# A change to a kernel

A Trainium2 kernel in raw Bass. Each change is traced through the code before it is run; then its result is given, and at the end why.

## The inputs

From the reference program:

~~~python
D_MODEL = 1024
BATCH = 1
SEQ = 256
DEPTH = 2
CHUNK = 64
Q_BLOCK = 128
EPS = 1e-6
NEG_INF = -1e30
GM_WIDTH = 512
GM_GROUPS = 4
GM_CH = GM_WIDTH // GM_GROUPS
GM_SPAN = 128
MLA_HEADS = 4
MLA_Q_RANK = 256
MLA_KV_RANK = 128
MLA_NOPE = 128
MLA_ROPE = 64
MLA_V = 128
ROPE_THETA = 10000.0
DIFF_HEADS = 4
DIFF_HEAD = 64
DIFF_V = 2 * DIFF_HEAD
REL_BUCKETS = 32
REL_MAX_DIST = 128
N_BRANCH = 3
BRANCH_WIDTH = 512
FFN_DENSE = 2816
N_EXPERTS = 8
TOP_K = 2
FFN_EXPERT = 3584
N_DENSE = (DEPTH + 1) // 2
N_MOE = DEPTH // 2
A_COLS = 2 * GM_WIDTH
C_Q_COLS = DIFF_HEADS * 2 * DIFF_HEAD
C_K_COLS = DIFF_HEADS * 2 * DIFF_HEAD
C_V_COLS = DIFF_HEADS * DIFF_V
IN_SIZES = (A_COLS, MLA_Q_RANK, MLA_KV_RANK, MLA_ROPE, C_Q_COLS, C_K_COLS, C_V_COLS)
IN_SPLITS = tuple(int(v) for v in np.cumsum(IN_SIZES)[:-1])
IN_WIDTH = int(sum(IN_SIZES))
kernel_name = 'hybrid_gmlp_mla_diffattn_moe_encoder'
~~~

The reference program's inputs, by name, type and shape:

~~~text
x: float32 [1, 256, 1024]
g_mix: float32 [2, 1024]
w_in: float32 [2, 1024, 3008]
gm_ln_g: float32 [2, 512]
gm_ln_b: float32 [2, 512]
gm_w_s: float32 [2, 4, 128, 128]
gm_b_s: float32 [2, 4, 128]
mla_g_cq: float32 [2, 256]
mla_g_ckv: float32 [2, 128]
mla_w_uq: float32 [2, 256, 768]
mla_w_ukv: float32 [2, 128, 1024]
diff_lq1: float32 [2, 64]
diff_lk1: float32 [2, 64]
diff_lq2: float32 [2, 64]
diff_lk2: float32 [2, 64]
diff_g_sub: float32 [2, 128]
rel_bias: float32 [32, 4]
w_gate: float32 [2, 3, 1024, 1024]
b_gate: float32 [2, 3, 1024]
w_branch: float32 [2, 3, 512, 1024]
w_o: float32 [2, 1024, 1024]
g_ffn: float32 [2, 1024]
ffn_w1: float32 [1, 1024, 2816]
ffn_w3: float32 [1, 1024, 2816]
ffn_w2: float32 [1, 2816, 1024]
moe_router: float32 [1, 1024, 8]
moe_w1: float32 [1, 8, 1024, 3584]
moe_w3: float32 [1, 8, 1024, 3584]
moe_w2: float32 [1, 8, 3584, 1024]
g_final: float32 [1024]
~~~

## The kernel

This version passes the check below. Parts that the changes do not touch are left out, as marked.

~~~python
import math
from contextlib import ExitStack
import concourse.bass as bass
from concourse import mybir
F32 = mybir.dt.float32
F32R = mybir.dt.float32r
I32 = mybir.dt.int32
ALU = mybir.AluOpType
ACT = mybir.ActivationFunctionType
AX = mybir.AxisListType
P = 128
TOKENS, D, DEPTH = 256, 1024, 2
NB = TOKENS // P
KD = D // P
# ... lines 15 to 17 left out
HEADS = 4
GM = 512
QR, KVR, NOPE, ROPE, VD = 256, 128, 128, 64, 128
HD = 64
QC = NOPE + ROPE
CW = QR + KVR + ROPE
FD, FE, NE = 2816, 3584, 8
# ... lines 25 to 28 left out
SLOT = P
EXTRA = 2 * TOKENS // (SLOT + 1)
SLOTS = NE + EXTRA
# ... lines 32 to 37 stand in the diff
    return min(PAIR, FE - PAIR * p)
def pair_units(p):
    return pair_width(p) // 256
ORDER = [(p, m, q) for p, m in ((0, 0), (0, 1), (1, 0), (1, 1), (0, 2), (2, 0), (2, 1), (1, 2), (3, 0), (3, 1), (2, 2), (3, 2))
         for q in range(pair_units(p))]
UNITS = len(ORDER)
assert UNITS == 42 and pair_width(PAIRS - 1) == 512
def unit_end(p, m):
    return max(n for n, (p2, m2, _) in enumerate(ORDER) if (p2, m2) == (p, m))
TURNS = [10, 10, 19, 19, 31, 31, 37]
TAKEN = [14, 14, 23, 23, 35, 35, 40]
GATHERED = 31
HE_TAKEN = [39, 40]
GATES_TURNED = 27
HE = 2 * PAIRS - 1
RING, EHI, EHI_WORK = 14, 4, 3
EARLY = 2
HI_OF = [n % 4 if n < 36 else (n - 36) % 3 for n in range(UNITS)]
# ... lines 56 to 63 left out
R_FFN = R_MIX + DEPTH * KD
# ... lines 65 to 68 left out
ROWS = R_BS + DEPTH * 4
G_ROUTE = R_FFN + KD
T_ID = 0
T_TRI = T_ID + P
T_IOTA = T_TRI + P
T_LOW = T_IOTA + SLOT
T_THR = T_LOW + NE * NE
T_EID = T_THR + NM
# ... lines 77 to 80 left out
T_W = T_SIN + NB * ROPE // 2
MIX_UNITS = 34
G_DQ, G_DK, G_C, G_DV, G_V, G_U = range(6)
G_GATES = [6, 7, 8, 9, 10, 13]
G_BRS = [11, 12, 14, 15, 16, 17]
# ... lines 86 to 88 left out
RAW, HI = 4, 3
# ... lines 90 to 95 left out
    first = sum(1 if i in G_BRS else 2 for i in range(g))
# ... lines 97 to 109 left out
USES = (
# ... lines 111 to 114 left out
    at = [k for k, _ in USES].index(key)
# ... lines 116 to 119 left out
def encoder(nc, ins, out):
    ctx = ExitStack()
    with ctx:
        arena_bytes = 212480
        base = -(-nc.sbuf_base // 512) * 512
        ctx.enter_context(nc.sbuf_tensor("arena", [P, arena_bytes // 4], F32))
        def at(name, offset, shape, dtype=F32):
            size = 4
            for n in shape[1:]:
                size *= n
            assert offset + size <= arena_bytes, name
            return nc.alloc_sbuf_tensor_at(name, shape, dtype, offset=base + offset)
        place = [0]
        def keep(name, shape, dtype=F32):
            size = 4
            for n in shape[1:]:
                size *= n
            t = at(name, place[0], shape, dtype)
            place[0] += -(-size // 32) * 32
            return t
        X = keep("X", [P, NB, D])
        over_xn = place[0]
# ... lines 142 to 146 left out
        over_mask = place[0]
        bmask = keep("bmask", [P, HEADS, SCORE])
        mmask = keep("mmask", [P, SCORE])
        tab = keep("tab", [P, T_W])
        pcol = keep("pcol", [P, ROWS])
# ... lines 152 to 165 left out
        work = place[0]
        def w(name, offset, shape, dtype=F32):
# ... lines 168 to 184 left out
        zeros = w("zeros", o, [P, D])
# ... lines 186 to 234 left out
        E_GATES, E_MERGED = 7, 3
# ... lines 236 to 239 left out
        eraw = [w(f"eraw{i}", a, [P, 2048]) for i, a in enumerate(at_unit)]
# ... lines 241 to 246 left out
        GT = w("GT", o + 10240, [SLOT, NB, P])
        o += 11264
        ysb = at("ysb", over_h + 8192, [SLOT, D])
# ... lines 250 to 255 stand in the diff
        lgT = keep("lgT", [NE, TOKENS])
        lg = keep("lg", [P, NB, NE])
        pair = keep("pair", [P, NB, NE * NE])
        pair2 = keep("pair2", [P, NB, NE * NE])
# ... lines 260 to 266 left out
        qS = keep("qS", [P, NB, SLOTS + 1])
        gS = keep("gS", [P, NB, SLOTS + 1])
        need = keep("need", [P, NM])
        idx = keep("idx", [P, NM])
        mm = keep("mm", [P, NM, NM])
        pick = keep("pick", [P, EXTRA, NM])
# ... lines 273 to 280 stand in the diff
        ealo = keep("ealo", [P, 8, SLOT], F32R)
        mark = keep("mark", [P, 1])
        counts = keep("counts", [P, NE])
        shift = keep("shift", [P, NE])
        row0 = keep("row0", [P, NE])
        over = keep("over", [P, NB, NE])
        placed = keep("placed", [P, NB, NE])
        mine_t = keep("mine_t", [P, 4, NB, NE])
        is_last = keep("is_last", [P, SLOTS])
# ... lines 290 to 293 left out
        big = [ctx.enter_context(nc.psum_tensor(f"big{i}", [P, 2, 512], F32)) for i in range(2)]
        small = ctx.enter_context(nc.psum_tensor("small", [P, 4, 512], F32))
        def sem(name):
            return ctx.enter_context(nc.semaphore(name))
# ... lines 298 to 377 left out
        counts_read = sem("counts_read")
# ... lines 379 to 386 left out
        routed = sem("routed")
        eraw_in = [sem(f"eraw_in{i}") for i in range(RING)]
        ehi_ready = sem("ehi_ready")
        elo_ready = sem("elo_ready")
        eunit_done = sem("eunit_done")
        g_ready = sem("g_ready")
        zero_ready = sem("zero_ready")
        zeroed = sem("zeroed")
        rows_ready = sem("rows_ready")
# ... lines 396 to 401 stand in the diff
        early_added = sem("early_added")
        gg_ready = sem("gg_ready")
        gather_done = sem("gather_done")
        he_ready = sem("he_ready")
        sil_done = sem("sil_done")
        act_done = sem("act_done")
        ahi_ready = sem("ahi_ready")
        alo_ready = sem("alo_ready")
        hid_turned = sem("hid_turned")
        hehi_ready = sem("hehi_ready")
        gt_done = sem("gt_done")
        gt_ready = sem("gt_ready")
        y_ready = sem("y_ready")
        y_first = sem("y_first")
# ... lines 416 to 419 left out
        skew = nc.dram_tensor("skew", [P, HEADS * (2 * TOKENS - 1)], F32, kind="Internal")
# ... lines 421 to 427 stand in the diff
            j = group_units(g).index(u)
            if g < 6:
                c0 = (DQ0, DK0, C0, DV0, V0, U0)[g]
                cols = CW if g == G_C else 512
                src = w_in[l, 512 * j:512 * j + 512, c0:c0 + cols]
            elif g in G_GATES:
                n, half = divmod(G_GATES.index(g), 2)
                src = w_gate[l, n, 512 * j:512 * j + 512, 512 * half:512 * half + 512]
            elif g in G_BRS:
                n, half = divmod(G_BRS.index(g), 2)
                src = w_branch[l, n, :, 512 * half:512 * half + 512]
# ... lines 439 to 461 left out
        def unit_view(t, n):
            p, m, _ = ORDER[n]
            return t[:, :].rearrange("p (k n) -> p k n", n=pair_width(p) if m < 2 else D)
        def hidden_tiles(p):
# ... lines 466 to 471 stand in the diff
            hi, lo = hidden_tiles(p)
            return hi[:, part, :], lo[:, part, :]
        def turn_bank(t):
            return 3 if t % 2 or t == HE - 1 else 2
# ... lines 476 to 479 left out
        def bc(ap, axis, shape):
            return ap.unsqueeze(axis).to_broadcast(shape)
        block = ctx.enter_context(nc.Block())
        @block.sync
        def _(sp):
# ... lines 485 to 507 left out
            def load_expert(s, e, first=False):
                for n in range(UNITS):
                    if not first or n >= RING:
                        sp.wait_ge(eunit_done, UNITS * s + (n - RING + 1))
                    elif n == 0:
                        sp.wait_ge(merged_ready, 4 * DEPTH)
                    elif n == E_GATES:
                        sp.wait_ge(freed[3], nth_use((DEPTH - 1, "MT3"))[1])
                    elif n == E_GATES + E_MERGED:
# ... lines 517 to 530 stand in the diff
            sp.wait_ge(out_done, 16 * 2 * NB)
        @block.gpsimd
        def _(pool):
# ... lines 534 to 568 left out
            for b, (c, keys) in enumerate(((0, P), (P, TOKENS))):
                src = bass.AP(skew, TOKENS - 1 - b * P, [[skew_row - 1, P], [width, HEADS], [1, keys]])
                pool.dma_start(bmask[:, :, c:c + keys], src).then_inc(bias_in, 16)
            gate_bias(0)
            pool.wait_ge(x_ready, 4)
            pool.memset(zeros[:, :], 0.0).then_inc(zero_ready, 1)
            pool.wait_ge(zero_ready, 1)
            for s in range(SLOTS + 1):
                pool.wait_ge(unit_done, MIX_UNITS + 6 + 3 * s // 2)
                pool.dma_start(xs_all[SLOT * s:SLOT * s + SLOT, :], zeros[:, :]).then_inc(zeroed, 16)
# ... lines 579 to 585 stand in the diff
            pool.wait_ge(freed[3], nth_use((DEPTH - 1, "MT3"))[1])
            row = ins["g_final"].rearrange("(a d) -> a d", a=1).to_broadcast([P, D])
# ... lines 588 to 591 left out
            for c in range(2):
                for b in range(NB):
                    pool.indirect_dma_start(xs_all[:, :], bass.IndirectOffsetOnAxis(ap=rowi[:, c, b:b + 1], axis=0),
# ... lines 595 to 606 stand in the diff
                slot_in(s + 1)
# ... lines 608 to 614 stand in the diff
            for i in range(2 * NB):
                c, b = divmod(i, NB)
                if i:
                    pool.wait_ge(early_added, i)
                pool.indirect_dma_start(ysb[:, :], None, y_all[:, :],
                                        bass.IndirectOffsetOnAxis(ap=rowi[:, c, b:b + 1], axis=0)).then_inc(early_in, 16)
                pool.wait_ge(early_in, 16 * (i + 1))
                pool.tensor_scalar(ysb[:, :], ysb[:, :], chosen[:, 2 + c, b:b + 1], None, ALU.mult).then_inc(early_scaled, 1)
                pool.wait_ge(early_scaled, i + 1)
                pool.tensor_tensor(X[:, b, :], X[:, b, :], ysb[:, :], ALU.add).then_inc(early_added, 1)
# ... lines 625 to 633 left out
        def first_place(k):
            t = (small[:, 3, :], small[:, 2, :], small[:, 1, :], big[1][:, 0, :])[k // 2]
# ... lines 636 to 641 stand in the diff
        def _(act):
            split = [0]
            def split_to(n):
                while split[0] <= min(n, NU - 1):
                    u = split[0]
                    _, kt, cols = units[u]
                    act.wait_ge(raw_in[u % RAW], 16 * (u // RAW + 1))
                    if u >= HI:
                        act.wait_ge(unit_done, u - HI + 1)
# ... lines 651 to 830 left out
            def gathered(s, i):
                act.wait_ge(gather_done, 2 * (s - 1) + i + 1)
                for k in range(4):
                    c = G_ROUTE + 4 * i + k
                    a = act.activation(hehi[:, 4 * i + k, :], gather_place(i, k), ACT.Copy, scale=pcol[:, c:c + 1])
                a.then_inc(hehi_ready, 1)
            def outputs(s, last_one=False):
                if last_one:
                    act.wait_ge(y_first, s + 1)
                    act.activation(ysb[:, 0:512], small[0:SLOT, 0, :], ACT.Copy).then_inc(y_half, 1)
                act.wait_ge(eunit_done, UNITS * s + UNITS)
                if last_one:
                    act.activation(ysb[:, 512:1024], small[0:SLOT, 1, :], ACT.Copy).then_inc(y_half, 1)
# ... lines 844 to 850 stand in the diff
                for n in range(UNITS):
                    if first and n == EHI - 1:
# ... lines 853 to 863 left out
                    if n == 3 and not first:
                        act.wait_ge(y_out, 16 * s)
                        outputs(s - 1)
                    for p in range(PAIRS):
# ... lines 868 to 874 stand in the diff
                        if n == TAKEN[t]:
                            if first and t == HE - 1:
                                act.wait_ge(scattered, 16 * 2 * NB)
                            turned(s, t)
                    if n == GATES_TURNED + 2 and first:
# ... lines 880 to 886 stand in the diff
            unit_hi(0, 0)
            act.activation(warm[:, 3:4], eps[:, :], ACT.Sqrt)
# ... lines 889 to 904 left out
            act.activation(nsd[:, 3, :], nvar[:, 3, :], ACT.Sqrt, scale=1.0 / D, bias=eps[:, :]).then_inc(sd_ready, 1)
# ... lines 906 to 908 left out
            for b in range(NB):
                act.activation(xn[:, b, :], X[:, b, :], ACT.Copy, scale=nrs[:, 3, b:b + 1]).then_inc(xn_ready[b], 1)
            for k in range(KD):
                act.wait_ge(first_gather, k // 2 + 1)
                a = act.activation(hehi[:, k, :], first_place(k), ACT.Copy, scale=pcol[:, G_ROUTE + k:G_ROUTE + k + 1])
# ... lines 914 to 922 stand in the diff
            act.activation(warm[:, 4:5], eps[:, :], ACT.Sqrt)
# ... lines 924 to 941 left out
        def _(dve):
            steps = [0]
            def own(ins):
                steps[0] += 1
                ins.then_inc(dve_step, 1)
                dve.wait_ge(dve_step, steps[0])
# ... lines 948 to 1014 left out
            def diff_scores(l, j):
                for i in range(4 * j, 4 * j + 4):
                    bank = wait_filled(l, f"D{i}")
# ... lines 1018 to 1021 left out
                dve.wait_ge(freed[3], nth_use((l, f"D{4 * j + 3}"))[1])
                m = st[:, 10 + j, :].rearrange("p (i b) -> p i b", b=2)
# ... lines 1024 to 1030 stand in the diff
                n, half = divmod(i, 2)
                dve.wait_ge(unit_done, group_end(l, G_GATES[i]))
# ... lines 1033 to 1037 left out
            def mixer(l):
# ... lines 1039 to 1237 left out
                split_to(u0 + MIX_UNITS)
                if l:
# ... lines 1240 to 1245 stand in the diff
                    else:
                        dve.wait_ge(unit_done, group_end(l, g))
                    part = X[:, b, 512 * (g - G_O):512 * (g - G_O) + 512]
                    dve.tensor_tensor(part, part, big[g % 2][:, b, :], ALU.add).then_inc(x_ready, 1)
# ... lines 1250 to 1329 left out
            places = small[:, 1, 0:NB * NE].rearrange("p (b e) -> p b e", b=NB)
            own(dve.scalar_tensor_tensor(pos[:, :, :], places, 1.0, sel[:, :, :], ALU.add, ALU.mult))
            own(dve.tensor_scalar(qS[:, :, 0:NE], pos[:, :, :], -1.0, None, ALU.add))
            iota = tab[:, T_IOTA:T_IOTA + SLOT]
            def picked():
                for b in range(NB):
# ... lines 1336 to 1342 stand in the diff
                own(dve.tensor_reduce(in_last[:, :, :], of_last[:, :, :, :], AX.X, ALU.add))
                for b in range(NB):
                    i = dve.tensor_scalar(Gg[:, b, :], iota, in_last[:, 0, b:b + 1], in_last[:, 1, b:b + 1],
# ... lines 1346 to 1352 stand in the diff
                                                 hehi[:, 4 * i + k, :].bitcast(F32), ALU.mult, ALU.subtract)
                d.then_inc(he_ready, 1)
            def gate_values():
# ... lines 1356 to 1358 left out
                own(dve.tensor_reduce(lsum[:, :], ex[:, :, :], AX.X, ALU.add))
                own(dve.reciprocal(lrec[:, :], lsum[:, :]))
# ... lines 1361 to 1385 stand in the diff
                        i = dve.tensor_tensor(tmp2[:, j, b, :, :], pick[:, :, :], bc(part[:, b, :], 1, [P, EXTRA, NM]), ALU.mult)
# ... lines 1387 to 1399 stand in the diff
                own(dve.tensor_tensor(over[:, :, :], over[:, :, :], placed[:, :, :], ALU.add))
                for c in range(2):
# ... lines 1402 to 1410 left out
            dve.tensor_copy(counts[:, :], small[:, 0, 0:NE]).then_inc(counts_read, 1)
            unit_lo(0, 1)
            for k in range(KD):
                dve.wait_ge(first_hehi, k // 2 + 1)
                d = dve.scalar_tensor_tensor(helo[:, k, :], first_place(k), pcol[:, G_ROUTE + k:G_ROUTE + k + 1],
                                             hehi[:, k, :].bitcast(F32), ALU.mult, ALU.subtract)
# ... lines 1417 to 1423 stand in the diff
            def slot(s, first=False):
                for n in range(UNITS):
                    if not first or n >= EARLY:
                        unit_lo(s, n)
# ... lines 1428 to 1433 stand in the diff
                    if n == 21 and first:
# ... lines 1435 to 1437 left out
                    for p in range(PAIRS):
                        if n == unit_end(p, 1) + 3:
                            dve.wait_ge(eunit_done, UNITS * s + unit_end(p, 1) + 1)
                            dve.wait_ge(sil_done, PAIRS * s + p + 1)
                            cols = slice(0, pair_width(p))
                            dve.tensor_tensor(hid[:, cols], hid[:, cols], flat2(big[1][0:SLOT, :, :])[:, cols],
                                              ALU.mult).then_inc(act_done, 1)
                    for t in range(HE):
# ... lines 1446 to 1456 stand in the diff
                dve.wait_ge(ss_ready, 4 + b + 1)
                dve.tensor_tensor(nvar[:, 4, b:b + 1], nss[:, 4, 0, b:b + 1], nss[:, 4, 1, b:b + 1],
                                  ALU.add).then_inc(var_ready, 1)
            for i in range(4):
# ... lines 1461 to 1463 left out
                dve.tensor_tensor(part, part, big[half][:, b, :], ALU.add).then_inc(spread_added, 1)
# ... lines 1465 to 1476 left out
        def _(pe):
# ... lines 1478 to 1563 left out
            def turn(o, src, n=P):
                return pe.transpose(o, src, ident[0:n, 0:n])
# ... lines 1566 to 1836 left out
            def slot(s, first=False):
                for n in range(UNITS):
                    p, m, q = ORDER[n]
                    tiles = unit_view(ehi[HI_OF[n]], n).shape[1]
                    if first and n < 4:
                        pe.wait_ge(first_he, n + 1)
                    elif not first and n in (0, 2):
                        pe.wait_ge(he_ready, 2 * (s - 1) + 1 + n // 2)
# ... lines 1845 to 1856 stand in the diff
                    xhi, xlo = (hehi, helo) if m < 2 else hidden_tiles(p)
                    first_t, last_t = (0, KD - 1) if m < 2 else (0 if p == 0 else -1, tiles * q + tiles - 1 if n == UNITS - 1 else -1)
                    def high(half, k):
                        t = tiles * q + k
                        cols = slice(512 * half, 512 * half + 512)
                        return with_high(out[0:SLOT, half, :], xhi[:, t, :], xlo[:, t, :], hi[:, k, cols], t == first_t)
                    def low(half, k):
                        t = tiles * q + k
                        cols = slice(512 * half, 512 * half + 512)
                        return with_low(out[0:SLOT, half, :], xhi[:, t, :], lo[:, k, cols], t == last_t)
                    if n == UNITS - 1:
# ... lines 1868 to 1874 stand in the diff
                        continue
# ... lines 1876 to 1882 stand in the diff
                    i.then_inc(eunit_done, 1)
                    if n == GATES_TURNED and first:
                        pe.wait_ge(gg_ready, 1)
                        pe.wait_ge(alo_ready, 4)
# ... lines 1887 to 1889 left out
                    for t in range(HE):
                        if n != TURNS[t]:
                            continue
                        pe.wait_ge(act_done, PAIRS * s + t // 2 + 1)
# ... lines 1894 to 1910 stand in the diff
                    i = pe.matmul(first_place(k), X[:, b, k * P:k * P + P], Gm[:, b, :], start=b == 0, stop=b == NB - 1)
# ... lines 1912 to 1920 stand in the diff
                for half in range(2):
# ... lines 1922 to 1953 left out
COLUMNS = ("g_mix", "g_ffn", "mla_g_cq", "mla_g_ckv", "diff_g_sub", "gm_b_s")
# ... lines 1955 to 1964 left out
    rows = np.concatenate([np.reshape(inputs[name], (-1, P)) for name in COLUMNS])
# ... lines 1966 to 1973 left out
~~~

## The check

Each version is built for the chip and then run in the instruction-level simulator with its race detector on. The run must end, and the outputs must be finite and agree with the reference within bounds. A version can fail by a data race, a semaphore race, a deadlock, NaN or inf, wrong values, a read of memory that it has not written, or a refusal by the build. The simulator fills memory that was never written with NaN and refuses most reads of bytes that still belong to an earlier tile.

## Change 1, to the kernel above

~~~diff
--- before.py
+++ after.py
@@ -32,6 +32,12 @@
 MORE = -(-TOKENS // SLOT) - 1
 NM = NE * MORE
 assert MORE == 1
+LIGHT, CAP = 3, 64
+RANKED = NE - 1
+def slot_row(s):
+    if isinstance(s, int) and s <= LIGHT:
+        return SLOT + CAP * (s - 1) if s else 0
+    return s * SLOT - CAP * LIGHT
 PAIRS = 4
 PAIR = 1024
 def pair_width(p):
@@ -250,6 +256,9 @@
         hid = at("hid", over_h + 12288, [SLOT, PAIR])
         eahi = at("eahi", over_mask, [P, 8, SLOT], F32R)
         xs = xn[:, 0, :]
+        he32 = at("he32", work + 8192 * (RAW + HI + E_GATES + E_MERGED), [P, KD, CAP])
+        ea32 = at("ea32", over_mask, [P, 8, CAP])
+        last32 = at("last32", over_xn + 4096, [P, 4, CAP])
         last_hi = at("last_hi", over_xn + 4096, [P, 4, SLOT], F32R)
         last_lo = at("last_lo", over_xn + 6144, [P, 4, SLOT], F32R)
         place[0] = work + o
@@ -273,8 +282,10 @@
         qm = keep("qm", [P, NB, NE])
         tmp = keep("tmp", [P, EXTRA, NM])
         tmp2 = keep("tmp2", [P, 2, NB, EXTRA, NM])
-        meta = keep("meta", [P, EXTRA + 2])
-        metai = keep("metai", [P, EXTRA + 2], I32)
+        meta = keep("meta", [P, SLOTS + 1])
+        metai = keep("metai", [P, SLOTS + 1], I32)
+        slot_of = keep("slot_of", [P, SLOTS])
+        room = keep("room", [P, NE])
         ones = keep("ones", [P, P])
         gfin = keep("gfin", [P, D])
         place[0] = -(-place[0] // 512) * 512
@@ -396,6 +407,9 @@
         scattered = sem("scattered")
         xs_in = sem("xs_in")
         y_out = sem("y_out")
+        y_left = sem("y_left")
+        light_turned = sem("light_turned")
+        light_taken = sem("light_taken")
         marked = sem("marked")
         early_in = sem("early_in")
         early_scaled = sem("early_scaled")
@@ -421,7 +435,7 @@
         skew_row = HEADS * (2 * TOKENS - 1)
         bias_line = nc.dram_tensor("bias_line", [HEADS, 2 * TOKENS - 1], F32, kind="Internal")
         xs_all = nc.dram_tensor("xs_all", [(SLOTS + 1) * SLOT, D], F32, kind="Internal")
-        y_all = nc.dram_tensor("y_all", [SLOTS * SLOT, D], F32, kind="Internal")
+        y_all = nc.dram_tensor("y_all", [slot_row(SLOTS), D], F32, kind="Internal")
         w_in, w_gate, w_branch, w_o = ins["w_in"], ins["w_gate"], ins["w_branch"], ins["w_o"]
         def mixer_unit(l, u):
             g = next(g for g in range(MIX_GROUPS) if u in group_units(g))
@@ -466,6 +480,10 @@
             if p == PAIRS - 1:
                 return last_hi[:, :, :], last_lo[:, :, :]
             return eahi[:, :, :], ealo[:, :, :]
+        def light_tiles(p):
+            return last32 if p == PAIRS - 1 else ea32
+        def light_width(p):
+            return pair_width(p) // 2
         def turn_tiles(t):
             p, half = divmod(t, 2)
             part = slice(4 * half, 4 * half + 4)
@@ -517,14 +535,11 @@
                         sp.wait_ge(unit_done, NU)
                     sp.dma_start(unit_view(eraw[n % RING], n), expert_unit(e, n)).then_inc(eraw_in[n % RING], 16)
             load_expert(0, 0, first=True)
-            with sp.Fori(1, NE) as s:
-                load_expert(s, s)
             sp.wait_ge(routed, 1)
-            last = sp.value_load(metai[0:1, EXTRA:EXTRA + 1], min_val=NE - 1, max_val=SLOTS - 1)
-            with sp.If(last > NE - 1):
-                with sp.Fori(NE, last + 1) as s:
-                    e = sp.value_load(metai[0:1, bass.ds(s - NE, 1)], min_val=0, max_val=NE - 1)
-                    load_expert(s, e)
+            last = sp.value_load(metai[0:1, SLOTS:SLOTS + 1], min_val=NE - 1, max_val=SLOTS - 1)
+            with sp.Fori(1, last + 1) as s:
+                e = sp.value_load(metai[0:1, bass.ds(s, 1)], min_val=0, max_val=NE - 1)
+                load_expert(s, e)
             for b in range(NB):
                 sp.wait_ge(x_ready, 12 + 2 * b + 2)
                 sp.dma_start(out[0, b * P:(b + 1) * P, 512:1024], xn[:, b, 512:1024]).then_inc(out_done, 16)
@@ -579,7 +594,7 @@
             for s in range(NE - 1, SLOTS):
                 pool.wait_ge(unit_done, MIX_UNITS + 6 + 3 * (s + SLOTS + 2 - NE) // 2)
                 done = y_out if s == NE - 1 else zeroed
-                pool.dma_start(y_all[SLOT * s:SLOT * s + SLOT, :], zeros[:, :]).then_inc(done, 16)
+                pool.dma_start(y_all[slot_row(s):slot_row(s) + SLOT, :], zeros[:, :]).then_inc(done, 16)
             pool.wait_ge(x_ready, 8)
             middle_weights(1)
             gate_bias(1)
@@ -595,12 +610,12 @@
                                             xn[:, b, :], None).then_inc(scattered, 16)
             pool.wait_ge(scattered, 16 * 2 * NB)
             def slot_in(s):
-                pool.dma_start(xs, xs_all[bass.ds(SLOT * s, SLOT), :]).then_inc(xs_in, 16)
+                pool.dma_start(xs, xs_all[bass.ds(slot_row(s), SLOT), :]).then_inc(xs_in, 16)
             slot_in(1)
             pool.tensor_tensor(mark[:, :], eps[:, :], eps[:, :], ALU.add).then_inc(marked, 1)
             pool.wait_ge(routed, 1)
-            last = pool.value_load(metai[0:1, EXTRA:EXTRA + 1], min_val=NE - 1, max_val=SLOTS - 1)
-            with pool.Fori(1, last + 1) as s:
+            last = pool.value_load(metai[0:1, SLOTS:SLOTS + 1], min_val=NE - 1, max_val=SLOTS - 1)
+            def result_waited(s):
                 pool.wait_ge(marked, 2 * s - 1)
                 pool.wait_ge(he_ready, 2 * s)
                 pool.tensor_tensor(mark[:, :], eps[:, :], eps[:, :], ALU.add).then_inc(marked, 1)
@@ -608,7 +623,18 @@
                 pool.wait_ge(marked, 2 * s)
                 pool.wait_ge(y_ready, s)
                 pool.tensor_tensor(mark[:, :], eps[:, :], eps[:, :], ALU.add).then_inc(marked, 1)
-                pool.dma_start(y_all[bass.ds(SLOT * (s - 1), SLOT), :], ysb[:, :]).then_inc(y_out, 16)
+            for s in range(1, LIGHT + 2):
+                result_waited(s)
+                if s == 1:
+                    pool.dma_start(y_all[0:SLOT, :], ysb[:, :]).then_inc(y_out, 16)
+                    continue
+                rows = slice(slot_row(s - 1), slot_row(s - 1) + CAP)
+                pool.dma_start(y_all[rows, 0:512], ysb[0:CAP, 0:512]).then_inc(y_left, 16)
+                pool.wait_ge(y_left, 16 * (s - 1))
+                pool.dma_start(y_all[rows, 512:1024], ysb[CAP:P, 0:512]).then_inc(y_out, 16)
+            with pool.Fori(LIGHT + 2, last + 1) as s:
+                result_waited(s)
+                pool.dma_start(y_all[bass.ds(slot_row(s - 1), SLOT), :], ysb[:, :]).then_inc(y_out, 16)
             pool.wait_ge(marked, 2 * last + 1)
             pool.wait_ge(y_out, 16 * (last + 1))
             pool.tensor_tensor(mark[:, :], eps[:, :], eps[:, :], ALU.add).then_inc(marked, 1)
@@ -636,6 +662,8 @@
             return t[:, SLOT * (k % 2):SLOT * (k % 2) + SLOT]
         def gather_place(i, k):
             return big[i][:, 1, SLOT * k:SLOT * k + SLOT]
+        def wide(s):
+            return 0 if isinstance(s, int) and s == 0 else s - LIGHT
         def flat2(ap):
             return ap.rearrange("p a n -> p (a n)")
         @block.scalar
@@ -844,7 +872,7 @@
                     return
                 act.activation(ysb[:, :], flat2(small[0:SLOT, 0:2, :]), ACT.Copy).then_inc(y_ready, 1)
             def turned(s, t):
-                act.wait_ge(hid_turned, HE * s + t + 1)
+                act.wait_ge(hid_turned, HE * wide(s) + t + 1)
                 hi, _ = turn_tiles(t)
                 act.activation(hi.rearrange("p a n -> p (a n)"), small[:, turn_bank(t), :], ACT.Copy).then_inc(ahi_ready, 1)
             def slot(s, first=False):
@@ -868,7 +896,7 @@
                         if n == unit_end(p, 0) + 4:
                             act.wait_ge(eunit_done, UNITS * s + unit_end(p, 0) + 1)
                             if p:
-                                act.wait_ge(hid_turned, HE * s + 2 * p)
+                                act.wait_ge(hid_turned, HE * wide(s) + 2 * p)
                             act.activation(hid[:, 0:pair_width(p)], flat2(big[0][0:SLOT, :, :])[:, 0:pair_width(p)],
                                            ACT.Silu).then_inc(sil_done, 1)
                     for t in range(HE):
@@ -880,7 +908,32 @@
                         act.wait_ge(gt_done, 1)
                         act.activation(GT[:, :, :].rearrange("j b t -> j (b t)"), small[0:SLOT, 2, 0:NB * P],
                                        ACT.Copy).then_inc(gt_ready, 1)
-                    if n in HE_TAKEN:
+                    if n in HE_TAKEN and not first:
+                        act.wait_ge(eunit_done, UNITS * s + unit_end(PAIRS - 1, 1) + 1)
+                        gathered(s + 1, HE_TAKEN.index(n))
+            def light_slot(s):
+                for n in range(UNITS):
+                    if n == 3:
+                        act.wait_ge(y_out, 16 * s)
+                        if s == 1:
+                            outputs(0)
+                        else:
+                            act.wait_ge(eunit_done, UNITS * s)
+                            act.activation(ysb[:, 0:512], small[:, 0, :], ACT.Copy).then_inc(y_ready, 1)
+                    for p in range(PAIRS):
+                        if n == unit_end(p, 0):
+                            act.wait_ge(eunit_done, UNITS * s + n + 1)
+                            if p:
+                                act.wait_ge(light_turned, PAIRS * (s - 1) + p)
+                            act.activation(hid[:, 0:light_width(p)], big[0][:, 0, 0:light_width(p)],
+                                           ACT.Silu).then_inc(sil_done, 1)
+                        if n == TURNS[2 * p]:
+                            act.wait_ge(light_turned, PAIRS * (s - 1) + p + 1)
+                            tiles = light_width(p) // P
+                            src = small[:, turn_bank(2 * p), 0:2 * tiles * CAP].rearrange("p (j h t) -> p j h t", j=tiles, h=2)
+                            dst = light_tiles(p)[:, 0:2 * tiles, :].rearrange("p (h j) t -> p j h t", h=2)
+                            act.activation(dst, src, ACT.Copy).then_inc(light_taken, 1)
+                    if n in HE_TAKEN and s == LIGHT:
                         act.wait_ge(eunit_done, UNITS * s + unit_end(PAIRS - 1, 1) + 1)
                         gathered(s + 1, HE_TAKEN.index(n))
             act.wait_ge(unit_done, NU - 3)
@@ -914,9 +967,11 @@
                 if k % 2:
                     a.then_inc(first_hehi, 1)
             slot(0, first=True)
+            for s in range(1, LIGHT + 1):
+                light_slot(s)
             act.wait_ge(routed, 1)
-            last = act.value_load(metai[0:1, EXTRA:EXTRA + 1], min_val=NE - 1, max_val=SLOTS - 1)
-            with act.Fori(1, last + 1) as s:
+            last = act.value_load(metai[0:1, SLOTS:SLOTS + 1], min_val=NE - 1, max_val=SLOTS - 1)
+            with act.Fori(LIGHT + 1, last + 1) as s:
                 slot(s)
             act.wait_ge(early_added, 2 * NB)
             outputs(last, last_one=True)
@@ -1024,7 +1079,7 @@
                 negated_max(sd[:, 4 * j:4 * j + 4, :], m[:, :, 0], 0, P)
                 negated_max(sd[:, 4 * j:4 * j + 4, :], m[:, :, 1], P, TOKENS).then_inc(dmax_ready, 1)
             def unit_lo(s, n):
-                dve.wait_ge(ehi_ready, UNITS * s + n + 1)
+                dve.wait_ge(ehi_ready, UNITS * wide(s) + n + 1)
                 dve.tensor_tensor(elo[n % RING][:, :], eraw[n % RING][:, :],
                                   ehi[HI_OF[n]][:, :].bitcast(F32), ALU.subtract).then_inc(elo_ready, 1)
             def gate(l, i):
@@ -1240,6 +1295,10 @@
                     dve.memset(ones[:, :], 1.0)
                     dve.memset(qS[:, :, :], -1.0)
                     dve.memset(gS[:, :, :], 0.0)
+                    dve.memset(meta[:, 0:1], 0.0)
+                    dve.memset(slot_of[:, 0:1], 0.0)
+                    dve.memset(room[:, 0:1], float(SLOT))
+                    dve.tensor_copy(slot_of[:, NE:SLOTS], tab[:, T_IOTA + NE:T_IOTA + SLOTS])
                 def add(b, g):
                     if b == 0:
                         dve.wait_ge(first_block, 4 * l + g - G_O + 1)
@@ -1336,7 +1395,7 @@
                     i = dve.tensor_scalar(Gm[:, b, :], iota, qS[:, b, 0:1], nrs[:, 3, b:b + 1], ALU.is_equal, ALU.mult)
                 i.then_inc(g_ready, 1)
             def gated():
-                own(dve.tensor_scalar(is_last[:, :], iota[:, 0:SLOTS], meta[:, EXTRA:EXTRA + 1], None, ALU.is_equal))
+                own(dve.tensor_scalar(is_last[:, :], slot_of[:, :], meta[:, SLOTS:SLOTS + 1], None, ALU.is_equal))
                 for j, part in enumerate((qS, gS)):
                     i = dve.tensor_tensor(of_last[:, j, :, :], part[:, :, 0:SLOTS], bc(is_last[:, :], 1, [P, NB, SLOTS]), ALU.mult)
                 own(i)
@@ -1346,7 +1405,7 @@
                                           ALU.is_equal, ALU.mult)
                 i.then_inc(gg_ready, 1)
             def gathered(s, i):
-                dve.wait_ge(hehi_ready, 2 * (s - 1) + i + 1)
+                dve.wait_ge(hehi_ready, 2 * (s - 1 - LIGHT) + i + 1)
                 for k in range(4):
                     c = G_ROUTE + 4 * i + k
                     d = dve.scalar_tensor_tensor(helo[:, 4 * i + k, :], gather_place(i, k), pcol[:, c:c + 1],
@@ -1361,25 +1420,39 @@
                 for b in range(NB):
                     i = dve.tensor_scalar(gS[:, b, 0:NE], ex[:, b, :], lrec[:, b:b + 1], None, ALU.mult)
                 own(i)
-            thr = tab[:, T_THR:T_THR + NM].rearrange("p (e r) -> p e r", r=MORE)
-            thr1 = tab[:, T_THR:T_THR + NM]
+            def ranked():
+                dve.wait_ge(counts_read, 1)
+                others = counts[:, 1:NE]
+                shape = [P, RANKED, RANKED]
+                less, even = (t[:, 0, 0:RANKED * RANKED].rearrange("p (e f) -> p e f", e=RANKED) for t in (pair, pair2))
+                before = tab[:, T_LOW:T_LOW + NE * NE].rearrange("p (e f) -> p e f", e=NE)[:, 1:NE, 1:NE]
+                dve.tensor_tensor(less, bc(others, 1, shape), bc(others, 2, shape), ALU.is_lt)
+                own(dve.tensor_tensor(even, bc(others, 1, shape), bc(others, 2, shape), ALU.is_equal))
+                own(dve.tensor_tensor(even, even, before, ALU.mult))
+                own(dve.tensor_tensor(less, less, even, ALU.add))
+                own(dve.tensor_reduce(slot_of[:, 1:NE], less, AX.X, ALU.add))
+                own(dve.tensor_scalar(slot_of[:, 1:NE], slot_of[:, 1:NE], 1.0, None, ALU.add))
+                dve.tensor_scalar(room[:, 1:NE], slot_of[:, 1:NE], float(LIGHT), float(CAP - SLOT), ALU.is_le, ALU.mult)
+                own(dve.tensor_tensor(even, bc(slot_of[:, 1:NE], 1, shape), bc(tab[:, T_IOTA + 1:T_IOTA + NE], 2, shape),
+                                      ALU.is_equal))
+                dve.tensor_scalar(room[:, 1:NE], room[:, 1:NE], float(SLOT), None, ALU.add)
+                own(dve.tensor_tensor(even, even, bc(tab[:, T_EID + 1:T_EID + NE], 1, shape), ALU.mult))
+                own(dve.tensor_reduce(meta[:, 1:NE], even, AX.X, ALU.add))
             def extra_slots():
-                dve.wait_ge(counts_read, 1)
-                own(dve.tensor_tensor(need[:, :].rearrange("p (e r) -> p e r", r=MORE), bc(counts[:, :], 2, [P, NE, MORE]),
-                                      thr, ALU.is_gt))
-                dve.tensor_reduce(meta[:, EXTRA:EXTRA + 1], need[:, :], AX.X, ALU.add)
+                own(dve.tensor_tensor(need[:, :], counts[:, :], room[:, :], ALU.is_gt))
+                dve.tensor_reduce(meta[:, SLOTS:SLOTS + 1], need[:, :], AX.X, ALU.add)
                 own(dve.tensor_tensor(mm[:, :, :], tab[:, T_TRIM:T_TRIM + NM * NM].rearrange("p (m n) -> p m n", n=NM),
                                       bc(need[:, :], 1, [P, NM, NM]), ALU.mult))
-                dve.tensor_scalar(meta[:, EXTRA:EXTRA + 1], meta[:, EXTRA:EXTRA + 1], float(NE - 1), None, ALU.add)
+                dve.tensor_scalar(meta[:, SLOTS:SLOTS + 1], meta[:, SLOTS:SLOTS + 1], float(NE - 1), None, ALU.add)
                 own(dve.tensor_reduce(idx[:, :], mm[:, :, :], AX.X, ALU.add))
                 for i in range(EXTRA):
                     d = dve.scalar_tensor_tensor(pick[:, i, :], idx[:, :], float(i), need[:, :], ALU.is_equal, ALU.mult)
                 own(d)
                 own(dve.tensor_tensor(tmp[:, :, :], pick[:, :, :], bc(tab[:, T_EID:T_EID + NM], 1, [P, EXTRA, NM]), ALU.mult))
-                dve.tensor_reduce(meta[:, 0:EXTRA], tmp[:, :, :], AX.X, ALU.add)
+                dve.tensor_reduce(meta[:, NE:SLOTS], tmp[:, :, :], AX.X, ALU.add)
             def extra_places():
                 for b in range(NB):
-                    i = dve.tensor_tensor(qm[:, b, :], qS[:, b, 0:NE], thr1, ALU.subtract)
+                    i = dve.tensor_tensor(qm[:, b, :], qS[:, b, 0:NE], room[:, :], ALU.subtract)
                 own(i)
                 for j, part in enumerate((qm[:, :, :], gS[:, :, 0:NE])):
                     for b in range(NB):
@@ -1387,13 +1460,15 @@
                 own(i)
                 dve.tensor_reduce(qS[:, :, NE:SLOTS], tmp2[:, 0, :, :, :], AX.X, ALU.add)
                 own(dve.tensor_reduce(gS[:, :, NE:SLOTS], tmp2[:, 1, :, :, :], AX.X, ALU.add))
-                dve.tensor_copy(metai[:, 0:EXTRA + 1], meta[:, 0:EXTRA + 1]).then_inc(routed, 1)
+                dve.tensor_copy(metai[:, :], meta[:, :]).then_inc(routed, 1)
             def destinations():
                 places = qS[:, :, 0:NE]
-                eid = tab[:, T_EID:T_EID + NE]
-                dve.tensor_scalar(row0[:, :], eid, float(SLOT), None, ALU.mult)
-                dve.tensor_scalar(shift[:, :], idx[:, :], float(SLOT), float(SLOT * (NE - 1)), ALU.mult, ALU.add)
-                own(dve.tensor_scalar(over[:, :, :], places, float(SLOT), None, ALU.is_ge))
+                own(dve.tensor_scalar(row0[:, :], slot_of[:, 0:NE], -1.0, float(LIGHT), ALU.add, ALU.min))
+                own(dve.tensor_scalar(row0[:, :], row0[:, :], 0.0, -float(CAP), ALU.max, ALU.mult))
+                own(dve.scalar_tensor_tensor(row0[:, :], slot_of[:, 0:NE], float(SLOT), row0[:, :], ALU.mult, ALU.add))
+                dve.tensor_scalar(shift[:, :], idx[:, :], float(SLOT), float(slot_row(NE)), ALU.mult, ALU.add)
+                own(dve.tensor_tensor(over[:, :, :], places, bc(room[:, :], 1, [P, NB, NE]), ALU.is_ge))
+                own(dve.tensor_tensor(shift[:, :], shift[:, :], room[:, :], ALU.subtract))
                 dve.tensor_tensor(placed[:, :, :], places, bc(row0[:, :], 1, [P, NB, NE]), ALU.add)
                 own(dve.tensor_tensor(shift[:, :], shift[:, :], row0[:, :], ALU.subtract))
                 own(dve.tensor_tensor(over[:, :, :], over[:, :, :], bc(shift[:, :], 1, [P, NB, NE]), ALU.mult))
@@ -1417,7 +1492,7 @@
                 if k % 2:
                     d.then_inc(first_he, 1)
             def turned(s, t):
-                dve.wait_ge(ahi_ready, HE * s + t + 1)
+                dve.wait_ge(ahi_ready, HE * wide(s) + t + 1)
                 hi, lo = turn_tiles(t)
                 dve.tensor_tensor(lo.rearrange("p a n -> p (a n)"), small[:, turn_bank(t), :],
                                   hi.rearrange("p a n -> p (a n)").bitcast(F32), ALU.subtract).then_inc(alo_ready, 1)
@@ -1428,6 +1503,7 @@
                     if n == 7 and first:
                         gate_values()
                     if n == 12 and first:
+                        ranked()
                         extra_slots()
                     if n == 16 and first:
                         destinations()
@@ -1446,11 +1522,32 @@
                         if n == TAKEN[t]:
                             turned(s, t)
                     if n in HE_TAKEN:
-                        gathered(s + 1, HE_TAKEN.index(n))
+                        if first:
+                            light_gathered(s + 1, HE_TAKEN.index(n))
+                        else:
+                            gathered(s + 1, HE_TAKEN.index(n))
+            def light_gathered(s, i):
+                dve.wait_ge(gather_done, 2 * (s - 1) + i + 1)
+                dve.wait_ge(eunit_done, UNITS * (s - 1) + unit_end(PAIRS - 1, 1) + 1)
+                src = big[i][:, 1, 0:4 * CAP].rearrange("p (k t) -> p k t", k=4)
+                gain = pcol[:, G_ROUTE + 4 * i:G_ROUTE + 4 * i + 4]
+                dve.tensor_tensor(he32[:, 4 * i:4 * i + 4, :], src, bc(gain, 2, [P, 4, CAP]), ALU.mult).then_inc(he_ready, 1)
+            def light_slot(s):
+                for n in range(UNITS):
+                    for p in range(PAIRS):
+                        if n == unit_end(p, 1):
+                            dve.wait_ge(eunit_done, UNITS * s + n + 1)
+                            dve.wait_ge(sil_done, PAIRS * s + p + 1)
+                            cols = slice(0, light_width(p))
+                            dve.tensor_tensor(hid[:, cols], hid[:, cols], big[1][:, 0, cols], ALU.mult).then_inc(act_done, 1)
+                    if n in HE_TAKEN:
+                        (gathered if s == LIGHT else light_gathered)(s + 1, HE_TAKEN.index(n))
             slot(0, first=True)
+            for s in range(1, LIGHT + 1):
+                light_slot(s)
             dve.wait_ge(routed, 1)
-            last = dve.value_load(metai[0:1, EXTRA:EXTRA + 1], min_val=NE - 1, max_val=SLOTS - 1)
-            with dve.Fori(1, last + 1) as s:
+            last = dve.value_load(metai[0:1, SLOTS:SLOTS + 1], min_val=NE - 1, max_val=SLOTS - 1)
+            with dve.Fori(LIGHT + 1, last + 1) as s:
                 slot(s)
             dve.wait_ge(early_added, 2 * NB)
             def last_sum(b):
@@ -1845,12 +1942,12 @@
                     if m < 2 and q == 0 and p:
                         pe.wait_ge((sil_done, act_done)[m], PAIRS * s + p)
                     if m == 2:
-                        pe.wait_ge(alo_ready, HE * s + (HE if p == PAIRS - 1 else 2 * p + 1 + q // 2))
+                        pe.wait_ge(alo_ready, HE * wide(s) + (HE if p == PAIRS - 1 else 2 * p + 1 + q // 2))
                         if n == unit_end(0, 2) - 3 and not first:
                             pe.wait_ge(y_ready, s)
                         elif n == unit_end(0, 2) - 3:
                             pe.wait_ge(counts_read, 1)
-                    pe.wait_ge(ehi_ready, UNITS * s + n + 1)
+                    pe.wait_ge(ehi_ready, UNITS * wide(s) + n + 1)
                     hi, lo = unit_view(ehi[HI_OF[n]], n), unit_view(elo[n % RING], n)
                     halves = range(pair_width(p) // 512 if m < 2 else 2)
                     out = big[m] if m < 2 else small
@@ -1868,7 +1965,7 @@
                         for half in halves:
                             for k in range(tiles):
                                 high(half, k)
-                            pe.wait_ge(elo_ready, UNITS * s + n + 1)
+                            pe.wait_ge(elo_ready, UNITS * wide(s) + n + 1)
                             for k in range(tiles):
                                 i = low(half, k)
                             i.then_inc((y_first, eunit_done)[half], 1)
@@ -1876,7 +1973,7 @@
                     for k in range(tiles):
                         for half in halves:
                             high(half, k)
-                    pe.wait_ge(elo_ready, UNITS * s + n + 1)
+                    pe.wait_ge(elo_ready, UNITS * wide(s) + n + 1)
                     for k in range(tiles):
                         for half in halves:
                             i = low(half, k)
@@ -1894,17 +1991,53 @@
                         if t == 4 and first:
                             pe.wait_ge(gt_ready, 1)
                         if t == HE - 1:
-                            pe.wait_ge(alo_ready, HE * s + HE - 1)
+                            pe.wait_ge(alo_ready, HE * wide(s) + HE - 1)
                         for k in range(4):
                             c = 512 * (t % 2) + k * P
                             i = turn(small[:, turn_bank(t), SLOT * k:SLOT * k + SLOT], hid[:, c:c + P], SLOT)
                         i.then_inc(hid_turned, 1)
                     if n == GATHERED:
-                        pe.wait_ge(xs_in, 16 * (s + 1))
-                        for j in range(2):
-                            for k in range(4):
-                                i = turn(gather_place(j, k), xs[:, (4 * j + k) * P:(4 * j + k + 1) * P])
-                            i.then_inc(gather_done, 1)
+                        gather(s + 1, CAP if first else SLOT)
+            def gather(s, rows):
+                pe.wait_ge(xs_in, 16 * s)
+                for j in range(2):
+                    for k in range(4):
+                        i = turn(big[j][:, 1, rows * k:rows * k + rows], xs[0:rows, (4 * j + k) * P:(4 * j + k + 1) * P], rows)
+                    i.then_inc(gather_done, 1)
+            def light_slot(s):
+                for n in range(UNITS):
+                    p, m, q = ORDER[n]
+                    if n == 0:
+                        pe.wait_ge(he_ready, 2 * s)
+                    if m < 2 and q == 0 and p:
+                        pe.wait_ge((sil_done, act_done)[m], PAIRS * s + p)
+                    if m == 2:
+                        pe.wait_ge(light_taken, PAIRS * (s - 1) + p + 1)
+                        if p == 0 and q == 0:
+                            pe.wait_ge(y_ready, s)
+                    pe.wait_ge(eraw_in[n % RING], 16 * (UNITS // RING * s + n // RING + 1))
+                    raw32 = unit_view(eraw[n % RING], n)
+                    tiles = raw32.shape[1]
+                    cols = light_width(p) if m < 2 else 512
+                    out, x32 = (big[m][:, 0, :], he32) if m < 2 else (small[:, 0, :], light_tiles(p))
+                    for k in range(tiles):
+                        t = tiles * q + k
+                        start = t == 0 and (m < 2 or p == 0)
+                        stop = t == KD - 1 if m < 2 else n == UNITS - 1 and k == tiles - 1
+                        for side in range(2):
+                            i = pe.matmul(out[CAP * side:CAP * side + CAP, 0:cols], x32[:, t, :],
+                                          raw32[:, k, cols * side:cols * side + cols], start=start, stop=stop)
+                        if n == UNITS - 1 and k == 0:
+                            i.then_inc(y_first, 1)
+                    i.then_inc(eunit_done, 1)
+                    for p in range(PAIRS):
+                        if n == TURNS[2 * p]:
+                            pe.wait_ge(act_done, PAIRS * s + p + 1)
+                            for j in range(light_width(p) // P):
+                                i = turn(small[:, turn_bank(2 * p), P * j:P * j + P], hid[:, P * j:P * j + P])
+                            i.then_inc(light_turned, 1)
+                    if n == GATHERED:
+                        gather(s + 1, CAP if s < LIGHT else SLOT)
             pe.wait_ge(g_ready, 1)
             for k in range(KD):
                 for b in range(NB):
@@ -1912,9 +2045,11 @@
                 if k % 2:
                     i.then_inc(first_gather, 1)
             slot(0, first=True)
+            for s in range(1, LIGHT + 1):
+                light_slot(s)
             pe.wait_ge(routed, 1)
-            last = pe.value_load(metai[0:1, EXTRA:EXTRA + 1], min_val=NE - 1, max_val=SLOTS - 1)
-            with pe.Fori(1, last + 1) as s:
+            last = pe.value_load(metai[0:1, SLOTS:SLOTS + 1], min_val=NE - 1, max_val=SLOTS - 1)
+            with pe.Fori(LIGHT + 1, last + 1) as s:
                 slot(s)
             pe.wait_ge(he_ready, 2 * last + 2)
             for b in range(NB):
~~~

### Trace

1. Hunks in order.
   - Constants: `LIGHT, CAP = 3, 64`, `slot_row`.
   - SBUF: `he32`, `ea32`, `last32`; wider `meta`/`metai`; new `slot_of`, `room`.
   - Semaphores: `y_left`, `light_turned`, `light_taken`. `y_all` shrinks.
   - SP: one loop over slots after `routed`, with the expert read from `metai`.
   - Pool: zeroing rows, `slot_in` rows, split stores for slots 1 to 3.
   - ACT: `wide(s)` counts, `light_slot`.
   - DVE: `ranked`, `room` for the threshold, new `destinations`, `light_gathered`, `light_slot`.
   - PE: `wide`, `gather`, `light_slot` with plain fp32 matmuls on `eraw`.

2. Unit order. Pairs 0 to 2 have 4 units per matrix, pair 3 has 2. The numbers are (0,0) 0-3, (0,1) 4-7, (1,0) 8-11, (1,1) 12-15, (0,2) 16-19, (2,0) 20-23, (2,1) 24-27, (1,2) 28-31, (3,0) 32-33, (3,1) 34-35, (2,2) 36-39, (3,2) 40-41. Light turns come at 10, 19, 31, 37.

3. Do row addresses agree? `slot_row` gives 0, 128, 192, 256, 320, ..., 832 for slot 8, and 1216 for 11. In `destinations`, `row0` is 128·slot − 64·clamp(slot−1, 0, 3): 0, 128, 192, 256, 320. An overflowing place becomes pos + 832 + 128·idx − room, which is `slot_row(8+idx)` plus the remainder. The Fori store uses s−1 ≥ 4, where the linear formula holds. `slot_in(1)` reads 128 rows across the next slot, but only 64 are transposed. All agree.

4. Ranking. `less[e][f]` is counts[f] < counts[e], and ties add the T_LOW mask, so `slot_of` is a permutation of 1..7 if that mask is strict (its data lines are left out). `even[e][f]` then tests slot_of[f] == e and sums the expert ids into `meta[e]`. Dependent DVE steps are separated by `own`; the unwrapped ones precede a later `own` before their reader. `meta` column 0 is memset, 1-7 ranked, 8-10 extra, 11 last, so the full `tensor_copy` reads written bytes.

5. Can three extra slots be too few, now that light rooms are 64? With all seven ranked experts at 65 the sum is 455, three extras, and one more heavy costs 64, making 519 > 512. Two light overflows need 6·65 = 390, plus one heavy 454, three extras. One light: 325 + 2·64 = 453, three extras; a third heavy gives 517. None light: four of 129 give 516. Expert 0 at 129 adds more still. A light expert above 192 would need 5·193 > 512, so one extra per expert suffices. EXTRA = 3 holds.

6. Last slot. `is_last` compares `slot_of` with `last` ≥ 7, so the chosen column has room 128 or is an extra. Zeroed rows 704-1216 cover every slot from 7 on. Early gathers therefore meet written rows.

7. Semaphores of the split paths. `ehi_ready`, `elo_ready`, `hid_turned`, `ahi_ready` and `alo_ready` grow only in slot 0 and slots ≥ 4; wide(4) = 1 gives 42 and 7, which match. `hehi_ready` for slot 4 waits for 2·0+i+1. `gather_done` grows by 2 each slot, so slot 4 waits 7 and 8. `he_ready` grows by 2 in every slot; the final wait 2·last+2 matches. `y_first` fires once per light slot. `eraw_in` in light unit n waits 16·(3s + n//14 + 1), as 42/14 = 3 loads per slot; the SP reloads only after `eunit_done`, which PE gives after reading.

8. Light deadlock walk, s = 1. PE at 0 waits `he_ready` 2, given in slot 0 at HE_TAKEN by `light_gathered` after `eunit_done` 36. ACT at 3 waits `y_out` 16, the initial zeroing store, then gives `y_ready` 1 from slot 0; silu p=0 follows. DVE at 7 multiplies. PE turns at 10; ACT takes at 10 and does silu p=1 at 11. PE 16 waits `light_taken` 1. Turns at 19 and 31 are preceded by takes waited at 16 and 28, so bank 2 is free. Pair 3 uses bank 3 at 37 and is waited at 40. The pool issues `slot_in(2)` after `he_ready` 2 and before PE's gather at 31. No cycle. For s=3, ACT's `gathered` at 39 follows its take at 37, whose `act_done` DVE gave at 35.

9. Buffers. `hid` p+1 is rewritten after `light_turned` of p. `ea32` p=1 is written after the turn at 19, which stands behind unit 19's matmuls on PE; the Trainium skill page on TensorE says matmuls complete in program order. p=2 likewise at 31. `last32` (1024 bytes at over_xn+4096) lies clear of `xs`. `he32` starts 17·8192 into work; which tensors stand there is in left-out lines. The wait for unit 35 protects the previous activations, its likely cover, and `he32` itself before rewriting. ACT's slot-4 `hehi` writes carry the same wait.

10. PSUM. Gate and up use bank 0 of each `big`, gathers bank 1, result `small` bank 0, turns 2 and 3. Reuse of `big` waits for `sil_done`/`act_done`; across slots PE has waited for `act_done` of pair 3 at 37, which implies the silu. Do two groups with `start` in one bank clear each other? Side 0 writes partitions 0-63 and side 1 64-127. The PSUM page of the Trainium skill states that the zero region is bank × written quadrants, so they are independent. The full 128-row readers find everything written.

11. Layout. `hid` rows 64-127 hold columns cols..2·cols. The transpose of tile j gives (h t) columns; destination tile h·tiles+j is hidden column h·cols+128j, which matches weight tile t. Pair 3: cols 256, tiles 2, four tiles. Operands are [128,64] by [128,≤512], one bank. `light_gathered` has one PSUM input.

12. The 3→4 seam. Heavy `outputs(3)` copies banks 0 and 1 into all of `ysb`; bank 1 holds slot 0's old written result, and the static pool trip s=4 stores only columns 0:512 from both partition halves. Is `ysb` overwritten early? `y_out` rises only after the right store, which is issued after waiting 16·(s−1) on `y_left`, so both reads ended.

13. Space. `slot_of` 64, `room` 32, `meta` and `metai` 32 each make about 160 bytes; the total cannot be formed from the printed lines.

14. No fault follows. The riskiest new access is `he32` over the activation area, closed by `eunit_done` for unit 35 and PE's `he_ready` wait. Next is the split `ysb` store, closed by `y_left`. The remaining doubt is hidden layout and arena slack; a pass is forecast.

Verdict before the run: it passes the check (chance of passing: 82 in 100).

### Result

The version passed the check. It also gave the right result on a Trainium2 chip.

## Why change 1 passed

A near version deadlocked:

~~~text
DeadlockException: Deadlock detected!
simulate(): machine quiescent with 27 timeline(s) still parked — deadlock:
  core 0 I-10149: parked on SemWait { wait: SyncWait { sync_type: semaphore, id: 251, ant_name: Some("y_half"), wait_mode: sem_ge_imm, wait_value: Some(1), wait_reg: None }, receive_overhead_ns: 29 }
  core 0 I-10170: parked on SemWait { wait: SyncWait { sync_type: semaphore, id: 96, ant_name: Some("barrier_Pool_Activation_PE_DVE_SP_gather"), wait_mode: sem_ge_imm, wait_value: Some(4), wait_reg: None }, receive_overhead_ns: 8 }
[cut]
~~~

From that version to this one (the hunks that bear on the fault; 7 others are left out):

~~~diff
--- before.py
+++ after.py
@@ -2022,4 +2028,6 @@
                             i = pe.matmul(out[CAP * side:CAP * side + CAP, 0:cols], x32[:, t, :],
                                           raw32[:, k, cols * side:cols * side + cols], start=start, stop=stop)
+                        if n == UNITS - 1 and k == 0:
+                            i.then_inc(y_first, 1)
                     i.then_inc(eunit_done, 1)
                     for p in range(PAIRS):
~~~

The place most easily broken is the count that the last output waits for. After the loops ACT runs `outputs(last, last_one=True)`, which begins with `act.wait_ge(y_first, s + 1)`, so `y_first` must have risen once in each of slots 0 to `last`. Slots 1 to 3 no longer run `slot(s)`, where the last unit gives `i.then_inc((y_first, eunit_done)[half], 1)`. What keeps the count right is in PE's `light_slot`: `if n == UNITS - 1 and k == 0: i.then_inc(y_first, 1)`.

With `last` = 7 the wait asks for 8. Slot 0, three light slots and slots 4 to 7 give 1 + 3 + 4 = 8. The near version lacks the light increment and gives 5. It stays three short for any `last`.

Its message names `y_half` at 1. The printed increments of `y_half` stand in `outputs` under `last_one`, the first behind that `y_first` wait, so ACT never gives it. The waiting instruction I-10149 is in left-out lines. I-10170 is parked on a barrier that wants 4 arrivals, a likely consequence.

The rule comes from the code: a wait on a per-slot count needs every slot path to increment it, unless its value leaves out the slots that do not, as `wide(s)` does. The message confirms the stall. The kernel before the change sent all slots through `slot`, so each incremented `y_first`.

The trace in hindsight. Step 7 touched the deciding fact, "`y_first` fires once per light slot", but did not set it against `y_first, s + 1`. Step 8 walked only the light slots and stopped before the final output, where the near version hung. Recounted and correct: 42 units, rows 704 to 1216, at most three extras, `gather_done` 7 and 8, growth of 160 bytes. Steps 9 and 13 rested partly on left-out lines, the tensors under `he32` and the space total, and step 4 on the unseen mask. The build settles space and the simulator pass any overlap it checks for that run; the chip result shows the output right for its inputs. Routings with other values of `last` are not run as far as shown.

To carry over. When some iterations move to a new path, list every semaphore the old path incremented and recompute each absolute wait after the loop, here `y_first` at `last + 1`, with the new path's increments.
